# A change to a kernel

A Trainium2 kernel in raw Bass. Each change is traced through the code before it is run; then its result is given, and at the end why.

## The inputs

From the reference program:

~~~python
D_MODEL = 1024
BATCH = 1
SEQ = 2048
DEPTH = 2
CHUNK = 64
D_MIX = D_MODEL
N_GROUPS = 4
GROUP_W = D_MIX // N_GROUPS
HEAD_DIM = 64
N_HEADS_G = GROUP_W // HEAD_DIM
FOX_BLOCK = 128
SWA_WINDOW = 128
SWA_CHUNKS = SWA_WINDOW // CHUNK
SWA_KV_HEADS = 2
KV_W = SWA_KV_HEADS * HEAD_DIM
RWKV_LORA = 64
RWKV_PRE = 3 * GROUP_W + 2 * RWKV_LORA
CONV_WIDTH = 3
ROPE_THETA = 10000.0
EPS = 1e-6
RWKV_LN_EPS = 64e-5
IN_COLS = (GROUP_W, GROUP_W, GROUP_W, N_HEADS_G, GROUP_W,
           RWKV_PRE, GROUP_W,
           GROUP_W, KV_W, KV_W, GROUP_W,
           GROUP_W, GROUP_W, GROUP_W, GROUP_W)
D_IN = 3 * GROUP_W + N_HEADS_G + GROUP_W + RWKV_PRE + GROUP_W + GROUP_W + 2 * KV_W + GROUP_W + 4 * GROUP_W
kernel_name = "hybrid_fox_rwkv7_swa_shortconv_trunk"
_drawn_inputs = setup_inputs
def setup_inputs(seed: int = 0) -> dict:
    key = jax.random.key(seed)
    ks = jax.random.split(key, 24)
    f32 = jnp.float32
    L = DEPTH
    def nrm(k, shape, scale):
        return jax.random.normal(k, shape, f32) * scale
    return {
        "x": nrm(ks[0], (BATCH, SEQ, D_MODEL), 1.0),
        "norm_g": 1.0 + nrm(ks[1], (L, D_MODEL), 0.02),
        "w_in": nrm(ks[2], (L, D_MODEL, D_IN), D_MODEL ** -0.5),
        "fox_b_f": 2.0 + nrm(ks[3], (L, N_HEADS_G), 0.5),
        "fox_q_norm": 1.0 + nrm(ks[4], (L, HEAD_DIM), 0.02),
        "fox_k_norm": 1.0 + nrm(ks[5], (L, HEAD_DIM), 0.02),
        "rwkv_mu": jax.random.uniform(ks[6], (L, RWKV_PRE), f32),
        "rwkv_w0": -3.0 + nrm(ks[7], (L, GROUP_W), 0.5),
        "rwkv_w_up": nrm(ks[8], (L, RWKV_LORA, GROUP_W), 0.1 * RWKV_LORA ** -0.5),
        "rwkv_a0": nrm(ks[9], (L, GROUP_W), 0.1),
        "rwkv_a_up": nrm(ks[10], (L, RWKV_LORA, GROUP_W), 0.5 * RWKV_LORA ** -0.5),
        "rwkv_k_k": 0.85 + nrm(ks[11], (L, GROUP_W), 0.05),
        "rwkv_k_a": 1.0 + nrm(ks[12], (L, GROUP_W), 0.05),
        "rwkv_r_k": nrm(ks[13], (L, N_HEADS_G, HEAD_DIM), 0.1),
        "rwkv_ln_g": 1.0 + nrm(ks[14], (L, GROUP_W), 0.02),
        "rwkv_ln_b": nrm(ks[15], (L, GROUP_W), 0.02),
        "swa_sinks": nrm(ks[16], (L, N_HEADS_G), 0.5),
        "swa_q_norm": 1.0 + nrm(ks[17], (L, HEAD_DIM), 0.02),
        "swa_k_norm": 1.0 + nrm(ks[18], (L, HEAD_DIM), 0.02),
        "conv_w": nrm(ks[19], (L, CONV_WIDTH, GROUP_W), CONV_WIDTH ** -0.5),
        "w_out": nrm(ks[20], (L, D_MIX, D_MODEL), D_MIX ** -0.5),
    }
def setup_inputs(seed=0):
    import zlib
    import numpy as np
    out = dict(_drawn_inputs(seed))
    spreads = {}
    factors = {'fox_q_norm': 8.0,
     'fox_k_norm': 8.0,
     'rwkv_w_up': 8.0,
     'rwkv_a0': 3.029,
     'rwkv_k_k': 4.39,
     'rwkv_ln_g': 7.222,
     'rwkv_ln_b': 6.724,
     'swa_sinks': 8.0,
     'swa_q_norm': 8.0,
     'swa_k_norm': 8.0}
    for name, (base, spread) in spreads.items():
        noise = np.random.default_rng([zlib.crc32(name.encode()), seed]).standard_normal(out[name].shape)
        drawn = base * np.exp(spread * noise) if base else spread * noise
        out[name] = __import__('jax').numpy.asarray(drawn.astype(out[name].dtype))
    for name, factor in factors.items():
        out[name] = (out[name] * factor).astype(out[name].dtype)
    return out
~~~

## The kernel

This version passes the check below. Parts that the changes do not touch are left out, as marked.

~~~python
import concourse.bass as bass
from concourse import mybir
from contextlib import ExitStack
import numpy as np
F32 = mybir.dt.float32
F32R = mybir.dt.float32r
BF16 = mybir.dt.bfloat16
ALU = mybir.AluOpType
ACT = mybir.ActivationFunctionType
AX = mybir.AxisListType
L, T, DM = 2, 2048, 1024
GW, HD, NH = 256, 64, 4
DIN = 3972
KC = DM // 128
TB = 512
NB = T // TB
NT = T // 128
PAD = 64
CH = 64
R_FQ, R_FK, R_FV, R_FF, R_FG = 0, 256, 512, 768, 772
R_PRE, R_RG, R_SQ, R_SK, R_SV, R_SG = 1028, 1924, 2180, 2436, 2564, 2692
# ... lines 22 to 29 left out
class Phase:
# ... lines 31 to 41 left out
    def sem(self, n):
        self.sems.append(self.nc.alloc_semaphore(f"{self.name}_{n}"))
# ... lines 44 to 47 left out
class Projector:
    def __init__(self, P, nc, l, w_in, h_hi, h_lo, projT):
# ... lines 50 to 55 left out
        self.raw_in, self.raw_free, self.whi_rdy = P.sem("raw_in"), P.sem("raw_free"), P.sem("whi_rdy")
# ... lines 57 to 64 left out
    def act_load(self, act, r, m=128):
        act.wait_ge(self.raw_free, 1)
        act.sem_inc(self.raw_free, -1)
        act.dma_start(self.raw[:, :, 0:m], self.wl[:, bass.ds(r, m)].rearrange("(k p) c -> p k c", p=128)).then_inc(self.raw_in, 16)
    def act_split(self, act, q, m=128):
        act.wait_ge(self.raw_in, 16)
        act.sem_inc(self.raw_in, -16)
# ... lines 72 to 112 left out
def phase_project(nc, l, x, w_in, par, consts, projT, h_hi, h_lo):
    with ExitStack() as ctx:
# ... lines 115 to 117 left out
        NX, NG, BT = 4, 3, TB // 128
# ... lines 119 to 132 left out
        def tiles(eng, body):
# ... lines 134 to 139 left out
        def _(sp):
# ... lines 141 to 163 left out
            tiles(sp, body)
# ... lines 165 to 169 left out
        def _(act):
# ... lines 171 to 199 left out
            tiles(act, body)
        @block.gpsimd
        def _(pool):
# ... lines 203 to 210 left out
            tiles(pool, lambda row, q, follows: J.pool_weights(pool, q))
        @block.tensor
        def _(pe):
# ... lines 214 to 236 left out
            tiles(pe, body)
        @block.vector
        def _(v):
# ... lines 240 to 262 left out
            tiles(v, body)
PREP_FILL = (("th", 16), ("lora", 24), ("ssk", 20), ("bs", 36))
SCAN_FILL = (("tok", 7), ("p2", 5), ("s3", 5), ("s4", 4), ("s5", 5), ("s6", 5), ("s7", 6), ("s8", 5), ("s9", 6), ("wz", 6), ("g", 8), ("c0", 10), ("c1", 22), ("y", 2))
assert sum(n for _, n in PREP_FILL) == sum(n for _, n in SCAN_FILL) == 3 * KC * NB
def units_done(plan, stage):
    unit, before = 3 * KC, 0
# ... lines 269 to 272 left out
def phase_rwkv_prep(nc, l, projT, par, lora, consts, rw, pend, w_in, h_hi, h_lo):
    with ExitStack() as ctx:
# ... lines 275 to 289 left out
        names = ("c_in", "half_rdy", "xs_rdy", "v_rdy", "v_st", "th_rdy", "lora_rdy", "t_rdy", "cum_rdy", "exp_rdy", "sqk_rdy", "ssk_rdy", "mx_rdy", "nrm_rdy", "rk_rdy", "bs_rdy", "out_rdy", "out_st", "pend_st")
# ... lines 291 to 303 left out
        def _(sp):
# ... lines 305 to 314 left out
            def body(i, q, row, follows):
                if follows is not None:
                    load(i + 1, 1 - q)
                sp.wait_ge(s["v_rdy"], 1)
                sp.sem_inc(s["v_rdy"], -1)
# ... lines 320 to 337 left out
        def _(v):
# ... lines 339 to 347 left out
            def body(i, q, row, follows):
# ... lines 349 to 359 left out
                ins.then_inc(s["v_rdy"], 1)
# ... lines 361 to 402 left out
        def _(act):
# ... lines 404 to 409 left out
            def body(i, q, row, follows):
# ... lines 411 to 437 left out
                evac("bs")
# ... lines 439 to 446 left out
        def _(pe):
            M = nc.tensor.matmul
            pe.wait_ge(s["c_in"], 64)
            def body(i, q, row, follows):
                tile = J.pe_tile(pe, q)
                def fill(stage):
                    for _ in range(dict(PREP_FILL)[stage]):
# ... lines 454 to 474 left out
                fill("bs")
            units(pe, body)
def phase_rwkv_scan(nc, l, rw, pend, consts, masks, mixT, w_in, projT, h_hi, h_lo):
    with ExitStack() as ctx:
# ... lines 479 to 511 left out
        def tiles(eng, body):
# ... lines 513 to 515 left out
        def _(sp):
# ... lines 517 to 530 left out
            def store(t, row, e):
                for b in range(NB):
                    if b == NB - 1:
                        take(sp, s["y_a"])
                        sp.dma_start(mixT[GW:2 * GW, bass.ds(t * 128, 128)].rearrange("(k p) t -> p k t", p=128), yst[:]).then_inc(s["y_st"], 16)
                    J.sp_store(sp, row, b)
            load(0, 0)
            for t in range(NT):
                if t + 1 < NT:
                    load(t + 1, (t + 1) % 2)
                store(t, R_RG + 128 * t, t % 2)
# ... lines 542 to 545 left out
        def _(pool):
            tiles(pool, lambda t, row, e: J.pool_weights(pool, e))
        @block.tensor
        def _(pe):
# ... lines 550 to 563 left out
            def body(t, row, e):
                tile = J.pe_tile(pe, e)
                def fill(stage):
                    for _ in range(dict(SCAN_FILL)[stage]):
# ... lines 568 to 616 left out
                for c, rdy, done, f in ((0, "s2_d", "s_m", "c0"), (1, "s_d", "s2_m", "c1")):
# ... lines 618 to 627 left out
                    ins.then_inc(s[done], 1)
# ... lines 629 to 634 left out
            tiles(pe, body)
        @block.vector
        def _(v):
# ... lines 638 to 700 left out
            tiles(v, body)
# ... lines 702 to 767 left out
def phase_head_norm(nc, l, projT, par, consts, rope, fa):
    with ExitStack() as ctx:
        P = Phase(nc, ctx, f"hn{l}")
        tiles = [(r * 128, False) for r in range(4)] + [(R_SQ + r * 128, True) for r in range(3)]
        NX, NR = len(tiles), 2 * len(tiles)
        steps = [(4, False), (0, False), (4, True), (5, False), (1, False), (5, True), (6, False), (2, False), (6, True), (3, False)]
        stores = [j for j, turn in steps if turn or not tiles[j][1]]
        pars, gsc = P.sb("pars", [128, NPAR]), P.sb("gsc", [128, NX])
        gather, spread = P.sb("gather", [128, NX, NR]), P.sb("spread", [NR, NX, 128])
# ... lines 777 to 780 left out
        rs, sw = P.sb("rs", [NR, T]), P.sb("sw", [128, T])
        f, g, one, F4 = P.sb("f", [4, T]), P.sb("g", [4, T]), P.sb("one", [4, T]), P.sb("F4", [4, 4, T])
        bk = [P.ps(f"bk{q}", [128, T]) for q in range(2)]
        names = ("c_in", "rope_in", "f_in", "z_rdy", "e_rdy", "cum_rdy", "fhi_rdy", "F_rdy", "F_st", "ss_rdy", "v_rdy", "r_rdy", "bk_rdy", "bk_free", "o_rdy", "st")
# ... lines 785 to 789 left out
        def _(sp):
# ... lines 791 to 793 left out
            sp.dma_start(spread[:], consts[0:NR, C_SPREAD:NCONST].rearrange("p (j c) -> p j c", j=NX)).then_inc(s["c_in"], 16)
            sp.dma_start(perm[:], consts[:, 896:1024]).then_inc(s["c_in"], 16)
            for j, (row, rot) in enumerate(tiles):
# ... lines 797 to 801 left out
            for j in stores:
                sp.wait_ge(s["o_rdy"], 1)
                sp.sem_inc(s["o_rdy"], -1)
                sp.dma_start(projT[tiles[j][0]:tiles[j][0] + 128, PAD:PAD + T], x[j][:]).then_inc(s["st"], 16)
# ... lines 806 to 808 left out
        def _(act):
# ... lines 810 to 825 left out
            act.wait_ge(s["v_rdy"], 1)
            act.sem_inc(s["v_rdy"], -1)
# ... lines 828 to 831 left out
        def _(pe):
# ... lines 833 to 836 left out
            for j in range(NX):
                pe.wait_ge(sq_rdy[j % 2], 1)
                pe.sem_inc(sq_rdy[j % 2], -1)
                for c in range(0, T, TB):
                    ins = M(bk[0][0:NR, c:c + TB], gather[:, j, :], sq[j % 2][:, c:c + TB], start=(j == 0), stop=(j == NX - 1))
# ... lines 842 to 844 left out
            pe.sem_inc(s["r_rdy"], -1)
            for n, (j, turn) in enumerate(steps):
                pe.wait_ge(s["bk_free"], 1)
                pe.sem_inc(s["bk_free"], -1)
                for c in range(0, T, TB):
                    if turn:
                        ins = M(bk[n % 2][:, c:c + TB], perm[:], x[j][:, c:c + TB], start=True, stop=True)
                    else:
                        ins = M(bk[n % 2][:, c:c + TB], spread[:, j, :], rs[:, c:c + TB], start=True, stop=True)
                ins.then_inc(s["bk_rdy"], 1)
        @block.vector
        def _(v):
            V = nc.vector
            v.wait_ge(s["f_in"], 16)
            v.sem_inc(s["f_in"], -16)
            v.wait_ge(s["c_in"], 64)
            V.tensor_scalar(f[:], f[:], pars[0:4, C_BF:C_BF + 1], None, ALU.add)
            v.drain()
            V.scalar_tensor_tensor(g[:], f[:], -1.0, f[:], ALU.mult, ALU.max).then_inc(s["z_rdy"], 1)
            V.tensor_copy(gsc[:], pars[:, C_GN:C_GN + 7])
            v.drain()
            for c in (0, 4):
                V.tensor_scalar(gsc[:, c:c + 2], gsc[:, c:c + 2], HD ** -0.5, None, ALU.mult)
            V.memset(one[:], 1.0)
            V.memset(F4[:, 2:4, :], 1.0)
            v.wait_ge(s["e_rdy"], 1)
            v.sem_inc(s["e_rdy"], -1)
            V.scalar_tensor_tensor(f[:], f[:], 0.0, g[:], ALU.min, ALU.subtract)
            v.drain()
            V.tensor_tensor_scan(g[:], one[:], f[:], 0.0, ALU.mult, ALU.add).then_inc(s["cum_rdy"], 1)
            v.wait_ge(s["fhi_rdy"], 1)
            v.sem_inc(s["fhi_rdy"], -1)
            V.scalar_tensor_tensor(F4[:, 1, :], g[:], -1.0, F4[:, 0, :], ALU.mult, ALU.subtract).then_inc(s["F_rdy"], 1)
            v.wait_ge(s["ss_rdy"], 1)
            v.sem_inc(s["ss_rdy"], -1)
            V.tensor_scalar(rs[:], bk[0][0:NR, :], 1.0 / HD, EPS, ALU.mult, ALU.add).then_inc(s["v_rdy"], 1)
            v.drain().then_inc(s["bk_free"], 2)
            for n, (j, turn) in enumerate(steps):
                v.wait_ge(s["bk_rdy"], 1)
                v.sem_inc(s["bk_rdy"], -1)
                if turn:
                    if j == 4:
                        v.wait_ge(s["rope_in"], 16)
                        v.sem_inc(s["rope_in"], -16)
                    v.drain()
                    V.tensor_tensor(sw[:], bk[n % 2][:], cs[:, 1, :], ALU.mult).then_inc(s["bk_free"], 1)
                    V.tensor_tensor(x[j][:], x[j][:], cs[:, 0, :], ALU.mult)
                    v.drain()
                    V.tensor_tensor(x[j][:], x[j][:], sw[:], ALU.add).then_inc(s["o_rdy"], 1)
                else:
                    V.scalar_tensor_tensor(x[j][:], x[j][:], gsc[:, j:j + 1], bk[n % 2][:], ALU.mult, ALU.mult).then_inc(s["bk_free"], 1)
                    if not tiles[j][1]:
                        v.drain().then_inc(s["o_rdy"], 1)
def phase_fox(nc, l, projT, fa, consts, mixT):
    with ExitStack() as ctx:
        P = Phase(nc, ctx, f"fx{l}")
        two = range(2)
        NQ, QT = T // TB, TB // 128
        NR = 2 * NQ
        KX = HD + 3
        ident, cm = P.sb("ident", [128, 128]), P.sb("cm", [128, 128])
        identb, cmb = P.sb("identb", [128, 128], BF16), P.sb("cmb", [128, 128], BF16)
        ones = P.sb("ones", [128, HD])
        rq, rk = ([P.sb(f"{n}{h}", [HD, 2, TB]) for h in two] for n in ("rq", "rk"))
        rv = P.sb("rv", [128, 2, TB])
        Q1, K1 = ([[P.sb(f"{n}{p}{h}", [128, T], F32R) for h in two] for p in two] for n in ("qa", "ka"))
        Q2, K2 = ([[P.sb(f"{n}{p}{h}", [KX, T], F32R) for h in two] for p in two] for n in ("qb", "kb"))
        vs = [P.sb(f"vs{p}", [128, NT, 128]) for p in two]
        NP = 4
        prob = [P.sb(f"prob{q}", [128, 2, TB]) for q in range(NP)]
        sumd, sump = ([P.sb(f"{n}{e}", [128, 2, TB]) for e in two] for n in ("sumd", "sump"))
        nm = [P.sb(f"nm{p}", [128, 2, NT, NQ]) for p in two]
        LS = P.sb("LS", [128, QT, KX])
        rl = P.sb("rl", [128, TB])
        yo = P.sb("yo", [128, 2, TB])
        SS = [P.ps(f"SS{q}", [128, 2, TB]) for q in two]
        ST = [P.ps(f"ST{h}", [128, TB]) for h in two]
        O, LT = P.ps("O", [128, TB]), P.ps("LT", [128, TB])
        names = ("c_in", "c_rdy", "a_split", "k_split", "d_split", "p_split", "s_rdy", "m_rdy", "x_rdy",
                 "lt_rdy", "lt_free", "l_rdy", "v_rdy", "t_rdy", "p_rdy", "pv_done", "add_d", "add_p", "rl_rdy", "o_free", "rl_free", "yo_rdy")
# ... lines 925 to 955 stand in the diff
                    order.append(turns.pop(0)[1])
            ahead(len(stat[0]))
# ... lines 958 to 964 stand in the diff
                    if R > 0 and j == 0:
# ... lines 966 to 975 stand in the diff
        lt_n = {}
# ... lines 977 to 987 stand in the diff
        def _(sp):
# ... lines 989 to 995 stand in the diff
                p, b = R // NQ, R % NQ
                cols, tok = slice(b * TB, (b + 1) * TB), slice(PAD + b * TB, PAD + (b + 1) * TB)
                if R > 1:
                    sp.wait_ge(s["k_split"], R - 1)
                    sp.wait_ge(s["d_split"], R - 1)
                    sp.wait_ge(s["p_split"], R - 1)
                for h in two:
                    r = (2 * p + h) * HD
                    sp.dma_start(rq[h][:, R % 2], projT[R_FQ + r:R_FQ + r + HD, tok]).then_inc(raw_in[R % 2], 16)
                    sp.dma_start(rk[h][:, R % 2], projT[R_FK + r:R_FK + r + HD, tok]).then_inc(raw_in[R % 2], 16)
                    sp.dma_start(K2[p][h][HD:KX, cols].bitcast(F32), fa[4 * (2 * p + h):4 * (2 * p + h) + 3, cols]).then_inc(raw_in[R % 2], 16)
                if R > 1:
                    sp.wait_ge(s["lt_rdy"], lt_n["v", R - 2])
                sp.dma_start(rv[:, R % 2], projT[R_FV + 2 * p * HD:R_FV + 2 * p * HD + 128, tok]).then_inc(v_in[R % 2], 16)
                if R > 3:
                    store(R - 4)
            for R in range(NR - 4, NR):
                store(R)
            for q in two:
                sp.wait_ge(yo_st[q], 16 * NQ)
        @block.gpsimd
        def _(pool):
            G = nc.gpsimd
            G.memset(ones[:], 1.0)
            G.memset(LS[:], 1.0)
            pool.drain()
            for p in two:
                for h in two:
                    G.tensor_copy(Q2[p][h][HD:KX, :], LS[HD:KX, 0, 0:1].to_broadcast([KX - HD, T]))
# ... lines 1025 to 1031 stand in the diff
                    for h in two:
                        ins = G.tensor_copy(Q1[p][h][HD:128, Q * TB:(Q + 1) * TB], rq[h][:, R % 2])
                    ins.then_inc(s["p_split"], 1)
                if k == "m":
                    if by_pool(nt):
                        lo = max(0, x - QT * Q) * 128
                        pool.wait_ge(s["p_rdy"], 2 * (nt + 1))
                        pool.drain()
                        if x == 1:
                            if R > 2:
                                pool.wait_ge(s["lt_rdy"], lt_n["u", R - 2])
                            G.tensor_copy(sump[R % 2][:], prob[nt % NP][:]).then_inc(s["add_p"], 1)
                        else:
                            G.tensor_tensor(sump[R % 2][:, :, lo:TB], sump[R % 2][:, :, lo:TB], prob[nt % NP][:, :, lo:TB], ALU.add).then_inc(s["add_p"], 1)
                    nt += 1
        @block.tensor
        def _(pe):
            M, Tr = nc.tensor.matmul, nc.tensor.transpose
            pe.wait_ge(s["c_in"], 32)
            pe.wait_ge(s["c_rdy"], 2)
# ... lines 1052 to 1058 stand in the diff
                    pe.wait_ge(s["o_free"], R)
                for h in two:
# ... lines 1061 to 1067 stand in the diff
                        pe.wait_ge(s["lt_free"], lt_n[k, R] - 1)
                    for j in range(QT):
                        ins = Tr(LT[:, j * 128:(j + 1) * 128], rv[:, R % 2, j * 128:(j + 1) * 128], ident[:])
                    ins.then_inc(s["lt_rdy"], 1)
                if k == "s":
# ... lines 1073 to 1080 stand in the diff
                        ins = M(SS[ns % 2][:, h, 0:w], Q2[p][h][0:HD + 2, t * 128:(t + 1) * 128], K2[p][h][0:HD + 2, c * TB:c * TB + w], start=True, stop=(c < Q))
                        if c == Q:
                            ins = M(SS[ns % 2][:, h, w - 128:w], identb[:], cmb[:], start=False, stop=True)
                    ins.then_inc(s["s_rdy"], 1)
                    ns += 1
                if k == "l":
                    pe.wait_ge(s["x_rdy"], R + 1)
                    pe.wait_ge(s["lt_free"], lt_n[k, R] - 1)
                    for j in range(QT):
                        ins = Tr(LT[0:KX, j * 128:(j + 1) * 128], LS[:, j, :], ident[:])
                    ins.then_inc(s["lt_rdy"], 1)
                if k == "m":
# ... lines 1093 to 1103 stand in the diff
                        o, a, b = ST[h][:, lo:TB], slice(x * 128, (x + 1) * 128), slice(Q * TB + lo, (Q + 1) * TB)
                        M(o, K1[p][h][:, a], Q1[p][h][:, b], start=True, stop=False)
                        ins = M(o, K2[p][h][:, a], Q2[p][h][:, b], start=False, stop=not diag)
                        if diag:
                            ins = M(ST[h][:, lo:lo + 128], cmb[:], identb[:], start=False, stop=True)
                        ins.then_inc(s["t_rdy"], 1)
                    if late is not None:
                        values(*late)
                    late = (R, x, nt)
                    nt += 1
                if k == "o" and R == NR - 1:
                    values(*late)
                if k == "u":
                    n = last[R] - 1
                    pe.wait_ge(s["add_d"], adds_d[n])
                    if Q > 0:
                        pe.wait_ge(s["add_p"], adds_p[n])
                    pe.wait_ge(s["lt_free"], lt_n[k, R] - 1)
                    for h in two:
                        ins = M(LT[64 * h:64 * h + 64, :], ones[:], sumd[R % 2][:, h, :], start=True, stop=(Q == 0))
                    if Q > 0:
                        for h in two:
                            ins = M(LT[64 * h:64 * h + 64, :], ones[:], sump[R % 2][:, h, :], start=False, stop=True)
                    ins.then_inc(s["lt_rdy"], 1)
        @block.vector
        def _(v):
            V = nc.vector
            v.wait_ge(s["c_in"], 32)
            V.tensor_copy(identb[:], ident[:])
            V.tensor_copy(cmb[:], cm[:])
            v.drain().then_inc(s["c_rdy"], 1)
            ns = nt = 0
            late = None
# ... lines 1137 to 1143 stand in the diff
                    if R > 1:
                        v.wait_ge(s["lt_rdy"], lt_n["u", R - 2])
                    V.tensor_copy(sumd[R % 2][:], prob[i % NP][:]).then_inc(s["add_d"], 1)
                else:
# ... lines 1148 to 1154 stand in the diff
                    V.tensor_tensor(Q1[p][h][0:HD, c], rq[h][:, R % 2], Q2[p][h][0:HD, c].bitcast(F32), ALU.subtract)
                    ins = V.tensor_tensor(K1[p][h][HD:128, c], rk[h][:, R % 2], K2[p][h][0:HD, c].bitcast(F32), ALU.subtract)
                    if h == 1:
                        ins.then_inc(s["d_split"], 1)
                if k == "v":
                    v.wait_ge(s["lt_rdy"], lt_n[k, R])
                    V.tensor_copy(vs[p][:, QT * Q:QT * Q + QT, :], LT[:].rearrange("p (j c) -> p j c", j=QT)).then_inc(s["lt_free"], 1)
                    v.drain().then_inc(s["v_rdy"], 1)
                if k == "s":
                    t, c = stat[Q][x]
                    v.wait_ge(s["s_rdy"], ns + 1)
                    V.tensor_reduce(nm[p][:, :, t, c:c + 1], SS[ns % 2][:, :, 0:width(t, c)], AX.X, ALU.max, negate=True).then_inc(s["m_rdy"], 1)
                    ns += 1
                if k == "x":
                    if R > 0:
                        v.wait_ge(s["lt_rdy"], lt_n["l", R - 1])
                    v.drain()
                    for h in two:
                        a = (HD + 2, HD // 2 + 2)[h]
                        ins = V.tensor_reduce(LS[:, :, a:a + 1].rearrange("p t o -> p (t o)"), nm[p][:, h, QT * Q:QT * Q + QT, 0:Q + 1], AX.X, ALU.min)
                    ins.then_inc(s["x_rdy"], 1)
                if k == "m":
                    if late is not None:
                        add(*late)
                    late = (R, x, nt)
                    nt += 1
                if k == "o":
                    if R == NR - 1:
                        add(*late)
                if k == "u":
                    v.wait_ge(s["rl_rdy"], R + 1)
                    v.wait_ge(s["o_free"], R + 1)
                    V.tensor_tensor(yo[:, R % 2], yo[:, R % 2], rl[:], ALU.mult).then_inc(s["rl_free"], 1)
                    v.drain().then_inc(s["yo_rdy"], 1)
        @block.scalar
        def _(act):
            A = nc.scalar.activation
            nc.scalar.preload_act_table_set("natural_log_exp_and_others")
            nt = 0
            late = None
            def inverse(R):
                act.wait_ge(s["lt_rdy"], lt_n["u", R])
                if R > 0:
                    act.wait_ge(s["rl_free"], R)
                A(rl[:], LT[:], ACT.Ln).then_inc(s["lt_free"], 1)
# ... lines 1200 to 1206 stand in the diff
                    if R == 0:
                        act.wait_ge(s["c_rdy"], 2)
                    A(Q2[p][x][0:HD, c], rq[x][:, R % 2], ACT.Copy)
                    ins = A(K2[p][x][0:HD, c], rk[x][:, R % 2], ACT.Copy)
                    if x == 1:
                        act.drain().then_inc(s["a_split"], 1)
                if k == "r" and x == 2:
                    for h in two:
                        ins = A(K1[p][h][0:HD, c], rk[h][:, R % 2], ACT.Copy)
                    ins.then_inc(s["k_split"], 1)
                if k == "l":
                    act.wait_ge(s["lt_rdy"], lt_n[k, R])
                    for h in two:
                        a = (HD, HD // 2)[h]
                        ins = A(Q2[p][h][HD:KX, c], LT[a:a + 3, :], ACT.Copy)
                    ins.then_inc(s["lt_free"], 1)
                    act.drain().then_inc(s["l_rdy"], 1)
                if k == "o":
                    act.wait_ge(s["pv_done"], last[R])
                    if R > 1:
                        act.wait_ge(yo_st[R % 2], 16 * (R // 2))
                    A(yo[:, R % 2], O[:], ACT.Copy).then_inc(s["o_free"], 1)
                if k == "m":
                    lo = max(0, x - QT * Q) * 128
                    if nt >= NP:
                        act.wait_ge(s["pv_done"], nt - NP + 1)
                        act.wait_ge(s["add_d"], adds_d[nt - NP])
                        if adds_p[nt - NP]:
                            act.wait_ge(s["add_p"], adds_p[nt - NP])
                    for h in two:
                        act.wait_ge(s["t_rdy"], 2 * nt + 1 + h)
                        A(prob[nt % NP][:, h, lo:TB], ST[h][:, lo:TB], ACT.Exp).then_inc(s["p_rdy"], 1)
                    nt += 1
                if k == "u":
                    inverse(R)
def phase_swa_out(nc, l, projT, rw, par, consts, mixT, w_out, source, target):
    with ExitStack() as ctx:
        P = Phase(nc, ctx, f"so{l}")
        two = range(2)
        half = [slice(0, 64), slice(64, 128)]
        GC = 4
        B = GC * CH
        N = T // B
        KO = (0, 1, 2, 3, 6, 7, 4, 5)
        PAIRS = KO[0::2]
        wo_hi, wo_lo = P.sb("wo_hi", [128, KC, DM], F32R), P.sb("wo_lo", [128, KC, DM], F32R)
        NW = 5
        raw = [P.sb(f"raw{i}", [128, DM]) for i in range(NW)]
        ident, pars = P.sb("ident", [128, 128]), P.sb("pars", [128, NPAR])
        identb, none = P.sb("identb", [128, 128], BF16), P.sb("none", [128, CH], BF16)
        sink = P.sb("sink", [128, 2, 1])
        q = [P.sb(f"q{e}", [128, 2, B]) for e in two]
        k, v = ([P.sb(f"{n}{e}", [128, PAD + B]) for e in two] for n in ("k", "v"))
        va, pt = P.sb("va", [128, GC, 128]), P.sb("pt", [128, 2, GC, 128])
        pr = [P.sb(f"pr{e}", [128, 2, GC, 128]) for e in two]
        mx, es, ls = ([P.sb(f"{n}{e}", [128, 2, GC]) for e in two] for n in ("mx", "es", "ls"))
        y, g = ([P.sb(f"{n}{e}", [128, KC, B]) for e in two] for n in ("y", "g"))
        cv = [P.sb(f"cv{e}", [128, 3, 2, B + 2]) for e in two]
        bv = [P.sb(f"bv{e}", [128, 2, B]) for e in two]
        th = P.sb("th", [128, KC, B])
        m_hi, m_lo = ([P.sb(f"{n}{e}", [128, KC, B], F32R) for e in two] for n in ("m_hi", "m_lo"))
        NS = 4
        stage = [P.sb(f"stage{d}", [128, TB]) for d in range(NS)]
        S, PT = P.ps("S", [128, 2, GC, 128]), P.ps("PT", [128, 2, GC, 128])
        O, VT = P.ps("O", [128, GC, 2, CH]), P.ps("VT", [128, GC, 128])
        acc = [P.ps(f"acc{e}", [128, TB]) for e in two]
        names = ("c_in", "c_rdy", "s_rdy", "s_free", "x_rdy", "e_rdy", "l_rdy", "p_rdy", "t_rdy", "t_ev", "v_tr", "v_ev", "o_rdy", "o_ev",
                 "th_rdy", "g_rdy", "bv_rdy", "mix_rdy", "hi_rdy", "lo_rdy", "whi_rdy", "wlo_d", "wlo_p", "acc_rdy", "acc_free", "out_rdy")
        s = {n: P.sem(n) for n in names}
        a_in, g_in, y_in, cv_in = ([P.sem(f"{n}{e}") for e in two] for n in ("a_in", "g_in", "y_in", "cv_in"))
        w_in = [P.sem(f"w_in{c}") for c in range(KC)]
        x_in, x_st = ([P.sem(f"{n}{d}") for d in range(NS)] for n in ("x_in", "x_st"))
        block = ctx.enter_context(nc.Block())
        periods = range(-1, N)
        def by_pool(i):
            return i % 2 == 1
        @block.sync
        def _(sp):
            def load_attention(n):
                e = n % 2
# ... lines 1287 to 1289 left out
                sp.dma_start(k[e][:], projT[R_SK:R_SK + 128, n * B:n * B + PAD + B]).then_inc(a_in[e], 16)
                for h in two:
                    sp.dma_start(q[e][half[h]], projT[R_SQ + 128 * h:R_SQ + 128 * h + 128, PAD + n * B:PAD + (n + 1) * B].rearrange("(q c) t -> c q t", c=64)).then_inc(a_in[e], 16)
                sp.dma_start(v[e][:], projT[R_SV:R_SV + 128, n * B:n * B + PAD + B]).then_inc(a_in[e], 16)
            def load_rest(n):
                e, tok = n % 2, slice(n * B, (n + 1) * B)
                if n > 1:
                    sp.wait_ge(s["lo_rdy"], 4 * (n - 1))
                for i, r in enumerate((R_CB, R_CC, R_CX)):
                    sp.dma_start(cv[e][:, i], projT[r:r + GW, n * B + PAD - 2:(n + 1) * B + PAD].rearrange("(k p) t -> p k t", p=128)).then_inc(cv_in[e], 16)
                for i, r in ((0, R_FG), (2, R_RG), (6, R_CG)):
                    sp.dma_start(g[e][:, i:i + 2, :], projT[r:r + GW, PAD + n * B:PAD + (n + 1) * B].rearrange("(k p) t -> p k t", p=128)).then_inc(g_in[e], 16)
                for h in two:
                    sp.dma_start(g[e][half[h], 4:6, :], projT[R_SG + 128 * h:R_SG + 128 * h + 128, PAD + n * B:PAD + (n + 1) * B].rearrange("(q c) t -> c q t", c=64)).then_inc(g_in[e], 16)
                sp.dma_start(y[e][:, 0:4, :], mixT[0:512, tok].rearrange("(k p) t -> p k t", p=128)).then_inc(y_in[e], 16)
                sp.dma_start(bv[e][:], rw[5 * GW:6 * GW, tok].rearrange("(k p) t -> p k t", p=128)).then_inc(y_in[e], 16)
            def part(x, n, d):
                return x[n * B + d // 2 * 128:n * B + (d // 2 + 1) * 128, d % 2 * TB:(d % 2 + 1) * TB]
# ... lines 1308 to 1311 left out
            def store(n, d):
                sp.wait_ge(s["out_rdy"], NS * n + d + 1)
                sp.dma_start(part(target, n, d), stage[d][:]).then_inc(x_st[d], 16)
# ... lines 1315 to 1324 left out
            for n in range(N):
                if n + 2 < N:
                    load_rest(n + 2)
                for d in range(NS):
                    store(n, d)
# ... lines 1330 to 1439 left out
        def _(pe):
# ... lines 1441 to 1457 left out
            def turns(n):
# ... lines 1459 to 1495 left out
            for n in periods:
                if n >= 0:
                    product(n, 0)
                if n + 1 < N:
                    turns(n + 1)
# ... lines 1501 to 1511 left out
        def _(ve):
# ... lines 1513 to 1543 left out
            def convolve(n):
# ... lines 1545 to 1550 left out
                for p in two:
                    V.tensor_scalar(y_[:, 6 + p, :], cv_[:, 1, p, 2:B + 2], pars[:, C_CW + 4 + p:C_CW + 5 + p], None, ALU.mult)
                for w in (1, 0):
                    ve.drain()
                    for p in two:
                        V.scalar_tensor_tensor(y_[:, 6 + p, :], cv_[:, 1, p, w:B + w], pars[:, C_CW + 2 * w + p:C_CW + 2 * w + p + 1], y_[:, 6 + p, :], ALU.mult, ALU.add)
                ve.drain()
                V.tensor_tensor(y_[:, 6:8, :], y_[:, 6:8, :], cv_[:, 0, :, 2:B + 2], ALU.mult)
# ... lines 1559 to 1612 left out
def hybrid_trunk(nc, x, w_in, w_out, par, lora, consts, masks, rope, out, layers=L, debug=None):
    def dram(n, shape):
        return nc.dram_tensor(n, shape, F32, kind="ExternalOutput" if debug else "Internal").ap()
# ... lines 1616 to 1670 left out
def kernel(**inputs):
# ... lines 1672 to 1681 left out
    args = [nc.dram_tensor(n, v.shape, F32, kind="ExternalInput").ap() for n, v in feeds.items()]
    args.append(nc.dram_tensor("out", (T, DM), F32, kind="ExternalOutput").ap())
# ... lines 1684 to 1686 left out
~~~

## The check

Each version is built for the chip and then run in the instruction-level simulator with its race detector on. The run must end, and the outputs must be finite and agree with the reference within bounds. A version can fail by a data race, a semaphore race, a deadlock, NaN or inf, wrong values, a read of memory that it has not written, or a refusal by the build. The simulator fills memory that was never written with NaN and refuses most reads of bytes that still belong to an earlier tile. The race detector takes semaphore waits and drains, with what follows from them, as order. Queue order serves between TensorE's matmuls and transposes, except in the row-tile case below; on another engine it does not order a compute instruction's write after an earlier compute instruction's read, whatever the distance. It also counts as data races, when nothing orders them, two engines on one PSUM bank and 32-partition quadrant, reads included; two matmuls from different row tiles of one tiling mode into one bank and quadrant; and two Pool instructions in which different Q7 cores both read or both write the same 16 partitions, the cores being counted from each operand's start partition. A wait on an engine's compute instruction covers its earlier compute instructions. Most reads of SBUF or PSUM bytes last written under another tensor's name are refused, padding included.

## Change 1, to the kernel above

~~~diff
--- before.py
+++ after.py
@@ -925,31 +925,39 @@
         s = {n: P.sem(n) for n in names}
         raw_in, v_in, yo_st = ([P.sem(f"{n}{b}") for b in two] for n in ("raw_in", "v_in", "yo_st"))
         block = ctx.enter_context(nc.Block())
+        rounds = [(0, Q) for Q in range(NQ)] + [(1, NQ - 1 - Q) for Q in range(NQ)]
+        blocks = [min(R + 1, NQ) if R < NQ else 2 * NQ for R in range(NR)]
         stat = [[(t, c) for t in range(QT * Q, QT * Q + QT) for c in range(Q + 1)] for Q in range(NQ)]
         keys = [QT * Q + QT for Q in range(NQ)]
         def width(t, c):
             return min(TB, (t + 1) * 128 - c * TB)
         def plan():
             beside = [("r", 0, i) for i in range(4)] + [("v", 0, 0)]
+            splits = [(R, [("r", B, i) for B in bs for i in range(4)]) for R, bs in ((0, (1,)), (1, (2,)), (2, (3, 4)), (3, (5, 6, 7)))]
+            splits = dict(splits)
             for R in range(NR):
-                n = len(stat[R % NQ])
+                n, todo = len(stat[rounds[R][1]]), splits.get(R, [])
                 for i in range(n):
-                    if R + 1 < NR and i >= n - 4:
-                        beside.append(("r", R + 1, i - n + 4))
+                    if todo and i >= n - len(splits[R]):
+                        beside.append(todo.pop(0))
+                        if beside[-1][2] == 3:
+                            beside.append(("v", beside[-1][1], 0))
                     beside.append(("s", R, i))
                 beside.append(("x", R, 0))
-                if R + 1 < NR:
-                    beside.append(("v", R + 1, 0))
             turns, order, done, ns, nm = [], [], 0, 0, 0
-            total = sum(len(stat[R % NQ]) for R in range(NR))
+            total = sum(len(stat[Q]) for p, Q in rounds)
+            start = [sum(keys[Q] for p, Q in rounds[:R]) for R in range(NR)]
+            due = [sum(len(stat[Q]) for p, Q in rounds[:R + 1]) for R in range(NR)]
             def ahead(goal):
                 nonlocal done, ns
                 while done < len(beside) and (ns < goal or beside[done][0] == "x"):
+                    if beside[done][0] == "x" and turns:
+                        order.append(turns.pop(0)[1])
                     order.append(beside[done])
                     ns += beside[done][0] == "s"
                     if beside[done][0] == "x":
                         r = beside[done][1]
-                        turns.append((min(nm + 4, max(nm, sum(keys[i % NQ] for i in range(r)) - 1)), ("l", r, 0)))
+                        turns.append((min(nm + 4, max(nm, start[r] - 1)), ("l", r, 0)))
                     done += 1
             def turned(now):
                 while turns and turns[0][0] <= now:
@@ -958,7 +966,7 @@
             turned(1)
             ahead(len(stat[0]) + 3)
             for R in range(NR):
-                for j in range(keys[R % NQ]):
+                for j in range(keys[rounds[R][1]]):
                     turned(nm)
                     order.append(("m", R, j))
                     nm += 1
@@ -966,10 +974,11 @@
                         order.append(("o", R - 1, 0))
                     if R > 0 and j == 2:
                         order.append(("u", R - 1, 0))
-                    goal = len(stat[0]) + 3 + min(nm, 24) * 3 // 2 + max(0, nm - 24) * 19 // 20
+                    goal = 0
                     for r in range(1, NR):
-                        if nm >= sum(keys[i % NQ] for i in range(r)) - 4:
-                            goal = max(goal, sum(len(stat[i % NQ]) for i in range(r + 1)))
+                        if nm + 4 >= start[r - 1]:
+                            goal = due[r - 1] + (due[r] - due[r - 1]) * min(1, (nm + 4 - start[r - 1]) / (start[r] - start[r - 1]))
+                    goal = int(goal)
                     ahead(min(total, goal))
             return order + [("o", NR - 1, 0), ("u", NR - 1, 0)]
         order = plan()
@@ -977,11 +986,11 @@
         for k, R, x in order:
             if k in "lvu":
                 lt_n[k, R] = len(lt_n) + 1
-        tiles = [(R, j) for R in range(NR) for j in range(keys[R % NQ])]
-        last = [sum(keys[r % NQ] for r in range(R + 1)) for R in range(NR)]
+        tiles = [(R, j) for R in range(NR) for j in range(keys[rounds[R][1]])]
+        last = [sum(keys[Q] for p, Q in rounds[:R + 1]) for R in range(NR)]
         def by_pool(n):
             R, j = tiles[n]
-            return R % NQ > 0 and j % 2 == 1
+            return rounds[R][1] > 0 and j % 2 == 1
         adds_p = [sum(by_pool(i) for i in range(n + 1)) for n in range(len(tiles))]
         adds_d = [n + 1 - adds_p[n] for n in range(len(tiles))]
         @block.sync
@@ -989,7 +998,7 @@
             sp.dma_start(ident[:], consts[:, 0:128]).then_inc(s["c_in"], 16)
             sp.dma_start(cm[:], consts[:, 1024:1152]).then_inc(s["c_in"], 16)
             def store(R):
-                p, Q = R // NQ, R % NQ
+                p, Q = rounds[R]
                 sp.wait_ge(s["yo_rdy"], R + 1)
                 sp.dma_start(mixT[2 * p * HD:2 * p * HD + 128, Q * TB:(Q + 1) * TB], yo[:, R % 2]).then_inc(yo_st[R % 2], 16)
             for R in range(NR):
@@ -1025,7 +1034,7 @@
             pool.drain().then_inc(s["c_rdy"], 1)
             nt = 0
             for k, R, x in order:
-                p, Q = R // NQ, R % NQ
+                p, Q = divmod(R, NQ) if k in "rv" else rounds[R]
                 if k == "r" and x == 0:
                     pool.wait_ge(raw_in[R % 2], 96 * (R // 2 + 1))
                     pool.drain()
@@ -1052,7 +1061,7 @@
             ns = nt = 0
             late = None
             def values(R, j, i):
-                p, Q = R // NQ, R % NQ
+                p, Q = rounds[R]
                 lo = max(0, j - QT * Q) * 128
                 pe.wait_ge(s["p_rdy"], 2 * (i + 1))
                 if j == 0 and R > 0:
@@ -1061,7 +1070,7 @@
                     ins = M(O[64 * h:64 * h + 64, lo:TB], vs[p][:, j, 64 * h:64 * h + 64], prob[i % NP][:, h, lo:TB], start=(j == 0), stop=(j == keys[Q] - 1))
                 ins.then_inc(s["pv_done"], 1)
             for k, R, x in order:
-                p, Q = R // NQ, R % NQ
+                p, Q = divmod(R, NQ) if k in "rv" else rounds[R]
                 if k == "v":
                     pe.wait_ge(v_in[R % 2], 16 * (R // 2 + 1))
                     if lt_n[k, R] > 1:
@@ -1073,8 +1082,10 @@
                     t, c = stat[Q][x]
                     w = width(t, c)
                     if x == 0:
-                        pe.wait_ge(s["a_split"], R + 1)
-                        pe.wait_ge(raw_in[R % 2], 96 * (R // 2 + 1))
+                        pe.wait_ge(s["a_split"], blocks[R])
+                        pe.wait_ge(raw_in[0], 96 * ((blocks[R] + 1) // 2))
+                        if blocks[R] > 1:
+                            pe.wait_ge(raw_in[1], 96 * (blocks[R] // 2))
                     if ns > 1:
                         pe.wait_ge(s["m_rdy"], ns - 1)
                     for h in two:
@@ -1093,11 +1104,11 @@
                     lo = max(0, x - QT * Q) * 128
                     diag = x >= QT * Q
                     if x == 0:
-                        pe.wait_ge(s["k_split"], R + 1)
-                        pe.wait_ge(s["d_split"], R + 1)
-                        pe.wait_ge(s["p_split"], R + 1)
+                        pe.wait_ge(s["k_split"], blocks[R])
+                        pe.wait_ge(s["d_split"], blocks[R])
+                        pe.wait_ge(s["p_split"], blocks[R])
                         pe.wait_ge(s["l_rdy"], R + 1)
-                        pe.wait_ge(s["v_rdy"], R + 1)
+                        pe.wait_ge(s["v_rdy"], blocks[R])
                     for h in two:
                         if nt > 0:
                             pe.wait_ge(s["p_rdy"], 2 * nt - 1 + h)
@@ -1137,7 +1148,7 @@
             def add(R, j, i):
                 if by_pool(i):
                     return
-                Q = R % NQ
+                Q = rounds[R][1]
                 lo = max(0, j - QT * Q) * 128
                 v.wait_ge(s["p_rdy"], 2 * (i + 1))
                 if j == 0:
@@ -1148,7 +1159,7 @@
                     v.drain()
                     V.tensor_tensor(sumd[R % 2][:, :, lo:TB], sumd[R % 2][:, :, lo:TB], prob[i % NP][:, :, lo:TB], ALU.add).then_inc(s["add_d"], 1)
             for k, R, x in order:
-                p, Q = R // NQ, R % NQ
+                p, Q = divmod(R, NQ) if k in "rv" else rounds[R]
                 if k == "r" and x > 1:
                     c, h = slice(Q * TB, (Q + 1) * TB), x - 2
                     v.wait_ge(s["a_split"], R + 1)
@@ -1200,7 +1211,7 @@
                 act.drain()
                 A(rl[:], rl[:], ACT.Exp, scale=-1.0).then_inc(s["rl_rdy"], 1)
             for k, R, x in order:
-                p, Q = R // NQ, R % NQ
+                p, Q = divmod(R, NQ) if k in "rv" else rounds[R]
                 c = slice(Q * TB, (Q + 1) * TB)
                 if k == "r" and x < 2:
                     act.wait_ge(raw_in[R % 2], 96 * (R // 2 + 1))
~~~

### Trace

1. Hunks in order.
- `rounds`, `blocks`, `plan()`: the head pair 1 rounds now run Q = 3, 2, 1, 0. Block splits ("r") and value turns ("v") move earlier, and the pacing `goal` is rewritten.
- `m` loop, `tiles`, `last`, `by_pool`: take Q from `rounds`.
- SP `store`: the address comes from `rounds`. The load loop is unchanged.
- Pool, PE, DVE, ACT: `divmod(R, NQ)` for "r" and "v", `rounds[R]` otherwise.
- PE: waits on a_split, raw_in, k_split, d_split, p_split and v_rdy use `blocks[R]`.
- No buffer, bank or tag is added.

2. Constants. NQ = 4, QT = 4, NR = 8. `rounds` is (0,0) (0,1) (0,2) (0,3) (1,3) (1,2) (1,1) (1,0). Keys per round are 4, 8, 12, 16, 16, 12, 8, 4. Stat counts per round are the same: 4, 8, 12, 16, 16, 12, 8, 4. So `start` = 0, 4, 12, 24, 40, 56, 68, 76 and `due` = 4, 12, 24, 40, 56, 68, 76, 80. `blocks` = 1, 2, 3, 4, 8, 8, 8, 8.

3. Does `todo.pop(0)` upset `i >= n - len(splits[R])`, as `todo` is the same list as `splits[R]`? In round 1, n = 8 with four items. At i = 4 the bound is 4; after a pop it is 5, met by i = 5, and so on to i = 7. Round 2 pops eight over i = 4..11 and round 3 pops twelve over i = 4..15. Every item is emitted, one per trip, so the list is complete. In round 3, block 5 goes at i = 4..7, block 6 at 8..11 and block 7 at 12..15, each before its `("s", 3, i)`.

4. Are the blocks ready for the rounds that read them? Round 4 is (1,3) and reads K and V of blocks 4 to 7 and Q of block 7. `blocks[4]` = 8, and the raw_in waits become 96*4 = 384 on each semaphore, which is all loads. Round 2 waits for three blocks: raw_in[0] 96*2 and raw_in[1] 96*1. These match blocks 0, 2 and 1, so the PE's new waits cover the data.

5. When does block 7 get split? `("r", 7, 0)` is appended just before `("s", 3, 12)`, the 37th "s" (24 + 12 + 1), so when the goal reaches 37. For r = 3, `goal = due[2] + 16 * (nm + 4 - 12) / 12`. At nm = 17 this is 24 + 12 = 36. At nm = 18 it is 37.33, int 37. The r = 4 term needs nm + 4 >= 24, so it does not apply yet. Hence `("r", 7, 0)` enters `order` at nm = 18, after `m(2, 5)`. Turns and "x" items do not delay it.

6. Where do the finishing items of round 2 stand? `("o", R - 1, 0)` comes at `j == 0` and `("u", R - 1, 0)` at `j == 2` of the next round. For R - 1 = 2 the "u" is appended in round 3 at j = 2, when nm = 24 + 3 = 27. So `("u", 2, 0)` follows `("r", 7, 0)` in `order`, and Pool, PE, VectorE and ScalarE each walk `order` in sequence.

7. What does the SP queue demand before loading block 7? The loader is unchanged: for each R it waits for the splits (R > 1), issues the six raw loads, then the rv load, then `if R > 3: store(R - 4)`. Its sequence is load 4, store(0), load 5, store(1), load 6, store(2), load 7. `store(R)` first does `sp.wait_ge(s["yo_rdy"], R + 1)`. So load 7 sits behind a wait for yo_rdy >= 3.

8. Who raises yo_rdy? Only VectorE under `if k == "u"`: `v.drain().then_inc(s["yo_rdy"], 1)`, once per round. The value 3 needs `("u", 2, 0)` on VectorE. Before that it waits `rl_rdy >= 3`, which comes from `inverse(2)`, called by ScalarE at the same item.

9. Can ScalarE get there? At `("r", 7, 0)` it does `act.wait_ge(raw_in[R % 2], 96 * (R // 2 + 1))`, that is raw_in[1] >= 384. The odd blocks 1, 3 and 5 give 288; the last 96 come only from load 7. ScalarE waits for load 7, SP waits in store(2) for yo_rdy 3, and yo_rdy 3 needs ScalarE's later "u". The cycle is closed: ScalarE -> SP -> VectorE -> ScalarE. The Pool waits on the same raw_in value at `("r", 7, 0)`, and VectorE stops at `("r", 7, 2)` on a_split >= 8. No timing breaks it, since the waits are in queue order.

10. Is it the change that closes the loop? Earlier, block 7's splits stood among the stat items of round 6, paced alongside round 5's tiles, long after "u" of round 2 in round 3. So the same store was harmless there.

11. Do earlier blocks pass, so that this point is reached? Load 5 needs yo_rdy 1 from `("u", 0, 0)` at nm = 7. `("r", 5, 0)` precedes the 29th "s", goal 29 at nm = 12 (24 + 5.33), which is later. Load 6 needs yo_rdy 2 from `("u", 1, 0)` at nm = 15. `("r", 6, 0)` precedes the 33rd "s". At nm = 15 the goal is 24 + 9.33, int 33, and "u" is appended before `ahead` in that trip, so it is just in time. Only block 7 is on the wrong side, by nine tiles.

12. Remaining places. The raw buffers have two slots, with reuse guarded by k_split, d_split and p_split >= R - 1 and, for rv, by the transpose count `lt_n["v", R - 2]`. "v" items are emitted in block order 0..7, so `v_rdy >= blocks[R]` counts them. "l" items stay in round order, and `lt_n` is numbered from `order`. By step 4 the operands arrive under their own names. The `yo` store address uses `rounds`, consistent with "o" and "u". No earlier failure appears.

13. Weighing: the deadlock is certain on every schedule, in `phase_fox` of the first layer. The Trainium skill's hang page names unsatisfiable semaphore waits as a usual cause of kernel-level hangs, and this is one. The forecast is a hang: ScalarE at raw_in[1] >= 384, SP at yo_rdy >= 3, VectorE at a_split >= 8 or an earlier wait.

Verdict before the run: it deadlocks (chance of passing: 3 in 100).

### Result

The version deadlocked.

~~~text
DeadlockException: Deadlock detected!
simulate(): machine quiescent with 27 timeline(s) still parked — deadlock:
  core 0 I-12527: parked on SemWait { wait: SyncWait { sync_type: semaphore, id: 121, ant_name: Some("fx0_yo_rdy"), wait_mode: sem_ge_imm, wait_value: Some(3), wait_reg: None }, receive_overhead_ns: 0 }
  core 0 I-12611: parked on SemWait { wait: SyncWait { sync_type: semaphore, id: 123, ant_name: Some("fx0_raw_in1"), wait_mode: sem_ge_imm, wait_value: Some(384), wait_reg: None }, receive_overhead_ns: 8 }
  core 0 I-13132: parked on SemWait { wait: SyncWait { sync_type: semaphore, id: 114, ant_name: Some("fx0_p_rdy"), wait_mode: sem_ge_imm, wait_value: Some(37), wait_reg: None }, receive_overhead_ns: 29 }
  core 0 I-14204: parked on SemWait { wait: SyncWait { sync_type: semaphore, id: 114, ant_name: Some("fx0_p_rdy"), wait_mode: sem_ge_imm, wait_value: Some(38), wait_reg: None }, receive_overhead_ns: 11 }
[cut]
~~~

## Trying a fix

Steps 7 to 9 found it: `fx0_yo_rdy` at 3 is SP in `store(2)`, ahead of load 7; `fx0_raw_in1` at 384 awaits that load. `p_rdy` 37 and 38 need tile 18; the message is cut. Loads must not queue behind stores; one SP reorder supplies this and keeps the new plan.

~~~diff
--- before.py
+++ after.py
@@ -1017,7 +1017,5 @@
                     sp.wait_ge(s["lt_rdy"], lt_n["v", R - 2])
                 sp.dma_start(rv[:, R % 2], projT[R_FV + 2 * p * HD:R_FV + 2 * p * HD + 128, tok]).then_inc(v_in[R % 2], 16)
-                if R > 3:
-                    store(R - 4)
-            for R in range(NR - 4, NR):
+            for R in range(NR):
                 store(R)
             for q in two:
~~~

Load 7 now waits only for splits through block 5 and its value transposes, all before `("r", 7, 0)` in `order`. The new risk is `yo` reuse: `("o", 2, 0)` needs `store(0)`, but it stands after tile 24, while block 7's split starts after tile 17, so all loads are issued by then. Store counts and addresses stay the same. A fault in the reordered rounds that the hang hid remains possible, though the counts agree. Chance of passing: 90 in 100.

The patched version passed the check.

The run confirms the cure in the simulator; the patched version was not run on a chip. The cause's "Loads must not queue behind stores" is too wide: a load may follow a store whose `yo_rdy` count arrives before that load is needed, as step 11 shows; only `store(2)` before load 7 closed the loop. The patch also places `store(0)` and `store(1)` behind the last loads, which the loop did not require. The new plan stays.

## Why change 1 failed

A load may stand behind `store(r)` on SP only if `("u", r, 0)` precedes, in the shared `order`, the first item that needs the load. The SP loader breaks this rule for `store(2)` and block 7: nm = 27 against 18.

The unchanged loader was safe in the passing kernel, where block 7's splits came after `("u", 2, 0)`.

By the code's waits a chip would hang too (not run); the Trainium skill's page on debugging hangs names unsatisfiable semaphore waits as a cause.

The trace in hindsight. Steps 5 to 9 decided it: nm = 18 against 27, and the load held behind `store(2)`. The nm values come from the code.

Step 9, "VectorE stops at `("r", 7, 2)` on a_split >= 8", is false. That item precedes the 39th "s", reached at nm = 20, while VectorE meets `add` for tile 18 at the 20th "m" first and parks on p_rdy 38. Step 13 repeats a_split but allows "an earlier wait".

Step 10, "paced alongside round 5's tiles", is only half true. In the old plan those splits precede the 61st to 64th "s", reached at nm = 43, 44, 46 and 47: the first two lie in round 4 (tiles 40 to 43), the last two in round 5. Its conclusion stands, as 43 is after 27.

Step 11's narrow pass for block 6 (nm = 15 against 15) is consistent with the message: SP got past `store(1)`. The patched version no longer depends on that margin, as no load stands behind a store. Its pass also agrees with step 12, that no other failure appears.

To carry over. When a plan moves loads' consumers earlier, recheck every wait that precedes those loads on the issuing queue, such as a store placed among them: find where the awaited increment now stands in the shared order relative to the first consumer of the load.
